# A change to a kernel

A Trainium2 kernel in raw Bass. Each change is traced through the code before it is run; then its result is given, and at the end why.

## The inputs

From the reference program:

~~~python
D_MODEL = 1024
BATCH = 1
SEQ = 1024
DEPTH = 1
GRID_W = 64
N_MEM = 256
HEAD_DIM = 64
NA_HEADS = 8
NA_WIDTH = NA_HEADS * HEAD_DIM
NA_KH = 8
NA_KW = 16
RW_HEADS = 4
RW_WIDTH = RW_HEADS * HEAD_DIM
RW_LORA_W = 64
RW_LORA_A = 64
RW_LORA_G = 128
RW_PROJ = 3 * RW_WIDTH + 2 * RW_LORA_W + 2 * RW_LORA_A + RW_LORA_G
MEM_HEADS = 4
MEM_WIDTH = MEM_HEADS * HEAD_DIM
D_MIX = NA_WIDTH + RW_WIDTH + MEM_WIDTH
P_IN = 3 * NA_WIDTH + RW_PROJ + MEM_WIDTH
MOE_GROUPS = 4
MOE_EXPERTS_PER_GROUP = 4
MOE_EXPERTS = MOE_GROUPS * MOE_EXPERTS_PER_GROUP
MOE_TOP_K = 2
MOE_D_FF = 512
MOE_BLOCK = 128
RMS_EPS = 1e-6
RW_GN_EPS = 64e-5
kernel_name = 'hybrid_natten_rwkv7_hmoe_encoder'
~~~

The reference program's inputs, by name, type and shape:

~~~text
x: float32 [1, 1024, 1024]
mem: float32 [1, 256, 1024]
attn_norm_w: float32 [1, 1024]
w_in: float32 [1, 1024, 2944]
na_q_norm_w: float32 [1, 64]
na_k_norm_w: float32 [1, 64]
na_rpb: float32 [1, 8, 15, 31]
rw_mu_prev: float32 [1, 1152]
rw_mu_next: float32 [1, 1152]
rw_w0: float32 [1, 2, 256]
rw_w2: float32 [1, 2, 64, 256]
rw_a0: float32 [1, 2, 256]
rw_a2: float32 [1, 2, 64, 256]
rw_g2: float32 [1, 128, 256]
rw_k_k: float32 [1, 256]
rw_k_a: float32 [1, 256]
rw_r_k: float32 [1, 4, 64]
rw_ln_w: float32 [1, 256]
rw_ln_b: float32 [1, 256]
mem_norm_w: float32 [1, 1024]
w_mem_kv: float32 [1, 1024, 512]
mem_q_norm_w: float32 [1, 64]
mem_k_norm_w: float32 [1, 64]
w_out: float32 [1, 1024, 1024]
ffn_norm_w: float32 [1, 1024]
moe_w_group: float32 [1, 1024, 4]
moe_b_group: float32 [1, 4]
moe_w_expert: float32 [1, 1024, 16]
moe_b_expert: float32 [1, 16]
moe_w_gate: float32 [1, 16, 1024, 512]
moe_w_up: float32 [1, 16, 1024, 512]
moe_w_down: float32 [1, 16, 512, 1024]
~~~

## The kernel

This version passes the check below. Parts that the changes do not touch are left out, as marked.

~~~python
from contextlib import ExitStack
import math
import concourse.bass as bass
from concourse import mybir
F32 = mybir.dt.float32
I32 = mybir.dt.int32
ALU = mybir.AluOpType
ACT = mybir.ActivationFunctionType
AX = mybir.AxisListType
ds = bass.ds
P = 128
D = 1024
KD = D // P
SEQ = 1024
TT = SEQ // P
# ... lines 16 to 20 left out
NA_PAIRS = 4
# ... lines 22 to 25 left out
CHUNK = 64
NCH = SEQ // CHUNK
NEG = -1.0e30
NG, NE, FF = 4, 16, 512
KF = FF // P
SURE = 2 * SEQ // P
ROW = 64
NOV = 32
# ... lines 34 to 39 stand in the diff
ENTRY = 8
HALF_READ, HALF_WRITE, WEIGHT, ROW_READ, ROW_WRITE = 0, 1, 2, 6, 7
NEXT_HALF = 3
EXPERTS = [NE // NG * g + i for i in range(NE // NG) for g in range(NG)]
RMS_EPS = 1e-6
# ... lines 45 to 55 left out
CCOLS = dict(ident=128, pair_ones=128, ones=128, before=128, fold=64, eps=1, gn_eps=1,
             l_mask_f=384, l_mask_b=384, below=32, iota=64, limits=14, token=8, keys=VCOLS)
# ... lines 58 to 89 left out
UNITS = [(d, p) for d in range(2) for p in range(RW_PAIRS)]
HALVES = [(h, half) for h in range(2) for half in range(2)]
SIDE = 32
def step_chunk(i, d):
    return i if d == 0 else NCH - 1 - i
def bias_background(pool, s, filled):
    neg = s.inp["neg_fill"].rearrange("c d k -> c (d k)")
# ... lines 97 to 137 left out
def projection(nc, s):
    with ExitStack() as c:
        def sb(name, shape):
            return c.enter_context(nc.sbuf_tensor("pj_" + name, shape, F32))
        def sem(name):
            return c.enter_context(nc.semaphore("pj_" + name))
# ... lines 144 to 167 left out
        block = c.enter_context(nc.Block())
# ... lines 169 to 213 left out
        def _(pool):
            pool.wait_ge(row_normed, NORM_TILES)
            assert bias_background(pool, s, bias_filled) == BIAS_FILLS
            for p in range(RW_PAIRS):
                pool.wait_ge(kk_ready, p + 1)
                for d in range(2):
                    pool.wait_ge(taken, (9 if p else 5) + d)
                    if p:
                        pool.wait_ge(round_done, 11 + d)
                        pool.wait_ge(stored[d], 16)
                    pool.tensor_tensor(unit[d][:, :, 2, :], chunks(kk(p)), chunks(a[d]), ALU.mult).then_inc(b_ready, 1)
                for d in range(2):
                    j = 2 * p + d
                    pool.wait_ge(b_ready, j + 1)
                    pool.wait_ge(exped, j + 1)
                    pool.wait_ge(bonus_ready, p + 1)
                    for f in (2, 3):
                        pool.tensor_tensor(unit[d][:, :, f, :], unit[d][:, :, f, :], chunks(cum[d]), ALU.mult).then_inc(unit_ready, 1)
                    pool.wait_ge(unit_ready, 2 * j + 2)
                    pool.wait_ge(scaled, 2 * j + 2)
                    pool.dma_start(s.p_dram[2 * d + p].rearrange("c p k -> p c k"), unit[d][:, :, :, :].rearrange("p c f t -> p c (f t)"))\
                        .then_inc(stored[d], 16)
            for d in range(2):
                pool.wait_ge(stored[d], 32)
        @block.sync
        def _(sp):
# ... lines 240 to 258 left out
            sp.dma_start(kv_w, s.inp["w_mem_kv"].rearrange("(k p) n -> p k n", p=P)).then_inc(kv_in, 16)
            for n in range(MEM_TILES + 2, NORM_TILES):
                load_rows(n)
            for t, col in enumerate(ORDER[:PLAIN_TILES]):
# ... lines 263 to 265 left out
                if t == 1:
                    sp.dma_start(w2, s.inp["rw_w2"].rearrange("d k n -> (d k) n")).then_inc(lora_in, 16)
                    sp.dma_start(a2, s.inp["rw_a2"].rearrange("d k n -> (d k) n")).then_inc(lora_in, 16)
                    sp.dma_start(g2, s.inp["rw_g2"]).then_inc(lora_in, 16)
# ... lines 270 to 299 left out
        def _(pe):
# ... lines 301 to 363 left out
            def item_sums(t):
                n, rows, _ = item(t)
# ... lines 366 to 385 left out
            for t, half in [(0, 0), (1, 0), (0, 1), (1, 1), *((t, half) for t in range(2, C_ALL) for half in range(2))]:
# ... lines 387 to 397 left out
                if t < 2:
                    pe.wait_ge(row_stored, NORM_TILES if half else HALF_READY)
                    if t == 1:
                        pe.wait_ge(values_out if half else keys_out, 2)
# ... lines 402 to 445 left out
        def _(act):
# ... lines 447 to 471 left out
            def gate(p):
                act.wait_ge(round_done, 13 + p)
                act.activation(s.mixT[:, 4 + p, :].rearrange("p (a n) -> p a n", a=2), ps_g[:, :, :], ACT.Copy).then_inc(taken, 1)
# ... lines 475 to 491 left out
            for m in range(2):
                act.activation(s.mv[:, m, :], ps[:, 1, 1, m * 256:(m + 1) * 256], ACT.Copy).then_inc(values_out, 1)
            for t, col in enumerate(ORDER):
                if item(t) is not None:
                    n, rows, _ = item(t)
# ... lines 497 to 514 left out
                if item(t) is not None:
                    n, rows, _ = item(t)
# ... lines 517 to 542 left out
                if t < RW_TILES:
                    act.wait_ge(prepared, 1)
                    act.activation(s.proj[:, col, :], both, ACT.Copy, scale=keep[:, col - C_RW:col - C_RW + 1]).then_inc(out0, 1)
                else:
# ... lines 547 to 556 left out
                    else:
                        act.activation(v_rows[t - PLAIN_TILES] if t >= PLAIN_TILES else s.proj[:, col, :], both, ACT.Copy).then_inc(plain_out, 1)
# ... lines 559 to 580 left out
        def _(dve):
# ... lines 582 to 753 left out
def attention(nc, s):
    with ExitStack() as c:
        def sb(name, shape):
            return c.enter_context(nc.sbuf_tensor(f"at_{name}", shape, F32))
        def sem(name):
            return c.enter_context(nc.semaphore(f"at_{name}"))
        widest = [key_count(MID, R) for R in range(2)]
        padded = [-(-w // HALF_P) * HALF_P for w in widest]
        tables = [sb(f"table{v}", [P, NA_PAIRS, sum(key_count(v, R) for R in range(2))]) for v in range(3)]
# ... lines 763 to 780 left out
        block = c.enter_context(nc.Block())
# ... lines 782 to 799 left out
        def _(sp):
            for i in range(2):
                load_products(sp, s, i)
            sp.wait_ge(s.ring_zeroed, 1)
            for i in range(2):
                load_inverses(sp, s, i)
            n = 0
            for v in (LEFT, RIGHT, MID):
                at = 0
                for R in range(2):
                    keys = key_count(v, R)
                    src = s.bias_dram[v, R].rearrange("(j a) q n -> a q j n", a=2)
                    for h in range(2):
                        p0 = slot(R, h) * HALF_P
                        n += 1
                        sp.wait_ge(scored, n)
                        sp.dma_start(tables[v][p0:p0 + HALF_P, :, at:at + keys], src[h]).then_inc(table_in[v], 16)
                    at += keys
        @block.gpsimd
        def _(pool):
            pool.memset(s.ring[:, :, :, :], 0.0).then_inc(s.ring_zeroed, 1)
            pool.memset(nothing[:, :], 0.0).then_inc(zeroed, 1)
            for R in range(2):
                pool.memset(pr_near[R][:, :, :], 0.0).then_inc(zeroed, 1)
            pool.wait_ge(s.values_stored, 64)
            for i, t in enumerate(COLUMN_ORDER):
                for m, n in enumerate(values(i)):
                    rows = P if m < 4 else HALF_P
                    if i < V_SLOTS:
                        pool.wait_ge(summed, 1 + 4 * i + m)
                    else:
                        pool.wait_ge(summed, len(MEMORY_STEPS) + (i - V_SLOTS + 1) * NA_PAIRS + min(m, NA_PAIRS - 1))
                    pool.indirect_dma_start(out=vring[i % V_SLOTS * 5 + m][0:rows, :], out_offset=None, in_=s.v_dram,
                                            in_offset=bass.IndirectOffsetOnAxis(ap=s.key_rows[0:rows, n:n + 1], axis=0)).then_inc(s.v_in[i % V_SLOTS], 16)
        @block.tensor
        def _(pe):
# ... lines 836 to 854 left out
            def turn(k):
# ... lines 856 to 897 left out
        def _(dve):
# ... lines 899 to 940 left out
        @block.scalar
        def _(act):
            for x in range(N + 2):
                if x < N:
                    for R in range(2):
                        act.wait_ge(biased, 2 * x + R + 1)
                        if x >= 3 and R == 0:
                            act.wait_ge(turned, x - 2)
                        n = keys_of(x, R)
                        act.activation(pr(x, R)[:, x % 3, 0:n], ssb[R][:, x % 2, 0:n], ACT.Exp, bias=nm[:, x % 2, R:R + 1], scale=-1.0,
                                       accum_out=rs[:, x % 3, R:R + 1]).then_inc(exped, 1)
                if x >= 2:
                    k = x - 2
                    act.wait_ge(turned, k + 1)
                    if k >= 2:
                        act.wait_ge(summed, k - 1)
                    cols = BASE[1] + -(-pieces(k, 1) // 2) * HALF_P
                    act.activation(ptb[:, k % 2, :, 0:cols], ps_t[:, :, 0:cols], ACT.Copy).then_inc(pt_ready, 1)
def load_products(sp, s, i):
    for d in range(2):
        src = bass.AP(s.p_dram.tensor, (2 * d * NCH + step_chunk(i, d)) * P * 4 * CHUNK, [[4 * CHUNK, P], [NCH * P * 4 * CHUNK, 2], [1, 4 * CHUNK]])
        sp.dma_start(s.units[i % 3][:, 2 * d:2 * d + 2, :, :].rearrange("p n f t -> p n (f t)"), src).then_inc(s.unit_in[i % 3], 16)
def load_inverses(sp, s, i):
    for q, (h, half) in enumerate(HALVES):
        for d in range(2):
            matrix = ((d * 2 + h) * NCH + step_chunk(i, d)) * 2 + half
            src = bass.AP(s.t_dram.tensor, matrix * SIDE * SIDE, [[SIDE, SIDE], [P * SIDE * SIDE, 2], [1, SIDE]])
            sp.dma_start(s.ring[q * SIDE:(q + 1) * SIDE, i % 4, 2 * d:2 * d + 2, half * SIDE:(half + 1) * SIDE], src).then_inc(s.ring_in[i % 4], 16)
HEADS = [(0, HD), (HD, P)]
def scan(nc, s):
    NU = len(UNITS)
    with ExitStack() as c:
        def sb(name, shape):
            return c.enter_context(nc.sbuf_tensor("sc_" + name, shape, F32))
        def sem(name):
            return c.enter_context(nc.semaphore("sc_" + name))
# ... lines 977 to 979 left out
        lm = room[:, 0:12 * NU * HD].rearrange("p (b n f v) -> p b n f v", b=2, n=NU, f=6)
        room = s.wd[1].rearrange("p k n -> p (k n)")
        wu, st, stp, sq = (room[:, a * HD:b * HD] for a, b in ((0, 4 * NU), (4 * NU, 5 * NU), (5 * NU, 6 * NU), (6 * NU, 6 * NU + 4 * RW_PAIRS)))
        wu = wu.rearrange("p (n f v) -> p n f v", n=NU, f=4)
        st, stp = (t.rearrange("p (n v) -> p n v", n=NU) for t in (st, stp))
        sq = s.sq = sq.rearrange("p (b a n v) -> p b a n v", b=2, a=2, n=RW_PAIRS)
        moment = s.moment
        ps = c.enter_context(nc.psum_tensor("sc_ps", [P, NU, 2, 512], F32))
        W, FIRST, LOW, U, Y, STATE = (HD * n for n in range(6))
        prods, masked, pre_scaled = (sem(n) for n in ("products", "masked", "pre_scaled"))
        w_sum, w_out, first_sum, first_out, low_sum, low_out, u_sum, u_out, y_sum, y_out, s_out = (
            sem(n) for n in ("w_sum", "w_out", "first_sum", "first_out", "low_sum", "low_out", "u_sum", "u_out", "y_sum", "y_out", "s_out"))
        y_summed, y_centred, y_squared, y_spread, y_rooted, y_inverted, y_scaled = (
            sem("y_" + n) for n in ("summed", "centred", "squared", "spread", "rooted", "inverted", "scaled"))
        def final_y(i):
            return yb[:, NCH - 1 - i:i + 1:2 * i + 1 - NCH, :, :]
        nc.all_engine_barrier()
        block = c.enter_context(nc.Block())
# ... lines 998 to 1014 stand in the diff
                load_products(sp, s, i)
# ... lines 1016 to 1025 stand in the diff
                if n == 0:
                    pe.wait_ge(s.unit_in[i % 3], 32 * (i // 3 + 1))
                f = s.units[i % 3]
                if i:
                    pe.wait_ge(masked, (i - 1) * NU + n + 1)
# ... lines 1031 to 1038 left out
            for n in range(NU):
                products(0, n)
            for i in range(NCH):
                f, t_inv, b = s.units[i % 3], s.ring[:, i % 4], i % 2
                for n, (d, p) in enumerate(UNITS):
                    at, ch = i * NU + n, step_chunk(i, d)
                    pe.wait_ge(masked, at + 1)
                    pe.wait_ge(s_out, at + 1)
                    if i:
                        pe.wait_ge(y_out, at - NU + 1)
# ... lines 1049 to 1053 left out
                if i + 1 < NCH:
                    products(i + 1, 0)
                pe.wait_ge(s.ring_in[i % 4], 128 * (i // 4 + 1))
                for n in range(NU):
                    at = i * NU + n
                    pe.wait_ge(w_out, at + 1)
# ... lines 1060 to 1062 left out
                if i + 1 < NCH:
                    products(i + 1, 1)
                for n in range(NU):
                    at = i * NU + n
# ... lines 1067 to 1069 left out
                    mm.then_inc(low_sum, 1)
                if i + 1 < NCH:
                    products(i + 1, 2)
                for n in range(NU):
                    at = i * NU + n
# ... lines 1075 to 1078 left out
                if i + 1 < NCH:
                    products(i + 1, 3)
                for n, (d, p) in enumerate(UNITS):
                    at, ch = i * NU + n, step_chunk(i, d)
# ... lines 1083 to 1089 left out
                    mm.then_inc(y_sum, 1)
        @block.vector
        def _(dve):
            def mask(i, n):
                at = i * NU + n
                dve.wait_ge(prods, at + 1)
                if i >= 2:
                    dve.wait_ge(y_sum, at - 2 * NU + 1)
                dve.tensor_tensor(lm[:, i % 2, n, :, :].rearrange("p f c -> p (f c)"), ps[:, n, 0, 0:6 * HD], s.l_mask[UNITS[n][0]], ALU.mult).then_inc(masked, 1)
            def centre(i):
                at = i - FINAL + 1
                dve.wait_ge(y_out, NU * (i + 1))
                if at > 3:
                    dve.wait_ge(y_centred, 2 * (at - 3))
                dve.tensor_reduce(moment[:, i % 3, MEAN], final_y(i), AX.X, ALU.add).then_inc(y_summed, 1)
# ... lines 1105 to 1108 left out
            def spread(i):
# ... lines 1110 to 1113 left out
                dve.tensor_reduce(moment[:, i % 3, VAR], sq[:, i % 2], AX.X, ALU.add).then_inc(y_spread, 1)
# ... lines 1115 to 1130 left out
            dve.memset(st[:, :, :], 0.0).then_inc(s_out, NU)
            for n in range(NU):
                mask(0, n)
            for i in range(NCH):
# ... lines 1135 to 1138 left out
                for n in range(NU):
                    at = i * NU + n
                    dve.wait_ge(low_sum, at + 1)
# ... lines 1142 to 1145 left out
                for n, (d, p) in enumerate(UNITS):
                    at, ch = i * NU + n, step_chunk(i, d)
                    dve.wait_ge(y_sum, at + 1)
# ... lines 1149 to 1151 left out
                    if i < NCH // 2:
# ... lines 1153 to 1155 left out
        @block.scalar
        def _(act):
# ... lines 1158 to 1169 left out
            def statistics(i):
                if FINAL <= i - 2 < NCH:
                    root(i - 2)
                if FINAL <= i - 1 < NCH:
                    square(i - 1)
            for i in range(NCH):
                for n, (d, p) in enumerate(UNITS):
                    act.wait_ge(s_out, i * NU + n + 1)
                    act.activation(stp[:, n, :], st[:, n, :], ACT.Copy, scale=s.ec[:, n, step_chunk(i, d):step_chunk(i, d) + 1]).then_inc(pre_scaled, 1)
                    act.wait_ge(w_sum, i * NU + n + 1)
                    act.activation(wu[:, n, 0, :], ps[:, n, 1, W:W + HD], ACT.Copy).then_inc(w_out, 1)
                for n in range(NU):
                    act.wait_ge(first_sum, i * NU + n + 1)
                    act.activation(wu[:, n, 1, :], ps[:, n, 1, FIRST:FIRST + HD], ACT.Copy, scale=-1.0).then_inc(first_out, 1)
                for n in range(NU):
                    act.wait_ge(u_sum, i * NU + n + 1)
                    act.activation(wu[:, n, 3, :], ps[:, n, 1, U:U + HD], ACT.Copy, scale=-1.0).then_inc(u_out, 1)
                statistics(i)
MEAN, VAR, ROOT, RATE = range(4)
FINAL = NCH // 2
ATTENTION, RWKV = (0, 1, 2, 3, 6, 7), (4, 5)
EARLY = 2
def out_products(pe, s, t, half, chunks):
    for k in chunks:
        mm = pe.matmul(s.ps_out[:, t % 2, half * 512:(half + 1) * 512], s.mixT[:, k, t * P:(t + 1) * P],
                       s.w_out[:, k, half * 512:(half + 1) * 512], start=(k == ATTENTION[0]), stop=(k == RWKV[-1]))
    return mm
def rwkv_out(nc, s):
    with ExitStack() as c:
        def sem(name):
            return c.enter_context(nc.semaphore("ro_" + name))
# ... lines 1201 to 1203 left out
        summed, centred, squared, spread, rooted, inverted, scaled = (
            sem(n) for n in ("summed", "centred", "squared", "spread", "rooted", "inverted", "scaled"))
        LAST = NCH - 1
        def final_y(i):
# ... lines 1208 to 1213 stand in the diff
                for i in range(NCH):
                    for p0, p1 in HEADS:
                        mm = pe.matmul(pair_ps[p][p0:p1, i * CHUNK:(i + 1) * CHUNK], yb[p0:p1, i, p, :], s.fold[p0:p1, :], start=True, stop=True)
                mm.then_inc(turned, 1)
            def bonus_sums(p):
                pe.wait_ge(stored, p + 1)
# ... lines 1220 to 1226 stand in the diff
                turn(p)
            out_products(pe, s, 0, 1, ATTENTION)
            bonus_sums(0)
            out_products(pe, s, 1, 0, ATTENTION)
            bonus_sums(1)
            out_products(pe, s, 1, 1, ATTENTION)
        @block.scalar
        def _(act):
            act.wait_ge(centred, 2)
            act.activation(s.sq[:, LAST % 2], final_y(LAST), ACT.Square).then_inc(squared, 1)
            for n, i in enumerate((LAST - 1, LAST)):
                act.wait_ge(spread, n + 1)
                act.activation(s.moment[:, i % 3, ROOT], s.moment[:, i % 3, VAR], ACT.Sqrt, bias=s.gn_eps, scale=1.0 / HD).then_inc(rooted, 1)
            for p in range(RW_PAIRS):
                act.wait_ge(turned, p + 1)
                act.activation(yt[:, p, :], pair_ps[p][:, :], ACT.Identity, scale=s.par("ln_w", 2)[:, p:p + 1], bias=s.par("ln_b", 2)[:, p:p + 1]).then_inc(stored, 1)
        @block.vector
        def _(dve):
            def scale(i, count):
                dve.reciprocal(s.moment[:, i % 3, RATE], s.moment[:, i % 3, ROOT]).then_inc(inverted, 1)
                dve.wait_ge(inverted, count)
                dve.tensor_tensor(final_y(i), final_y(i), s.moment[:, i % 3, RATE].unsqueeze(3).to_broadcast([P, 2, RW_PAIRS, HD]), ALU.mult).then_inc(scaled, 1)
            dve.tensor_reduce(s.moment[:, LAST % 3, MEAN], final_y(LAST), AX.X, ALU.add).then_inc(summed, 1)
            dve.wait_ge(summed, 1)
            for side, ch in enumerate((0, LAST)):
                dve.scalar_tensor_tensor(out=yb[:, ch], in0=s.moment[:, LAST % 3, MEAN, side].unsqueeze(2).to_broadcast([P, RW_PAIRS, HD]), scalar=-1.0 / HD,
                                         in1=yb[:, ch], op0=ALU.mult, op1=ALU.add).then_inc(centred, 1)
            dve.tensor_reduce(s.moment[:, (LAST - 1) % 3, VAR], s.sq[:, (LAST - 1) % 2], AX.X, ALU.add).then_inc(spread, 1)
            scale(LAST - 2, 1)
            dve.wait_ge(squared, 1)
            dve.tensor_reduce(s.moment[:, LAST % 3, VAR], s.sq[:, LAST % 2], AX.X, ALU.add).then_inc(spread, 1)
            dve.wait_ge(rooted, 1)
            scale(LAST - 1, 2)
            dve.wait_ge(rooted, 2)
            dve.wait_ge(centred, 2)
            scale(LAST, 3)
            for p in range(RW_PAIRS):
                v = s.proj[:, S_V + p, :]
                dve.wait_ge(bonus, p + 1)
                dve.tensor_tensor(v, pair_ps[p][:, :], v, ALU.mult).then_inc(with_v, 1)
                dve.wait_ge(with_v, p + 1)
                dve.wait_ge(stored, p + 1)
                dve.tensor_tensor(yt[:, p, :], yt[:, p, :], v, ALU.add).then_inc(joined, 1)
                dve.wait_ge(joined, p + 1)
                dve.tensor_tensor(s.mixT[:, 4 + p, :], yt[:, p, :], s.mixT[:, 4 + p, :], ALU.mult)
# ... lines 1272 to 1277 left out
def out_projection_router(nc, s):
    with ExitStack() as c:
        def sb(name, shape, dt=F32):
            return c.enter_context(nc.sbuf_tensor("op_" + name, shape, dt))
        def sem(name):
            return c.enter_context(nc.semaphore("op_" + name))
# ... lines 1284 to 1311 left out
        block = c.enter_context(nc.Block())
# ... lines 1313 to 1316 left out
        def _(sp):
            sp.dma_start(wf[:, :], s.inp["ffn_norm_w"].to_broadcast([P, D])).then_inc(router_in, 16)
            sp.dma_start(wr[:, :, 0:NG], s.inp["moe_w_group"].rearrange("(p k) n -> p k n", p=P)).then_inc(router_in, 16)
            sp.dma_start(wr[:, :, NG:], s.inp["moe_w_expert"].rearrange("(p k) n -> p k n", p=P)).then_inc(router_in, 16)
            sp.dma_start(br[:, 0:NG], s.inp["moe_b_group"].to_broadcast([P, NG])).then_inc(router_in, 16)
            sp.dma_start(br[:, NG:], s.inp["moe_b_expert"].to_broadcast([P, NE])).then_inc(router_in, 16)
            sp.wait_ge(zeroed, 1)
            sp.dma_start(s.tok_dram.rearrange("(p g n) c -> p g (n c)", p=P, n=16),
                         unused[:, :, :].rearrange("p n c -> p (n c)").unsqueeze(1).to_broadcast([P, NE * SLOTS // P // 16, 16 * ENTRY])).then_inc(cleared, 16)
            for load in expert_loads(s, EXPERTS[0], 0, 0):
                load(sp)
            expert_loads(s, EXPERTS[1], 1, 1)[2](sp)
            for t in range(TT):
                if t == TT - 1:
                    sp.wait_ge(done, 2 * TT)
                    for load in expert_loads(s, EXPERTS[1], 1, 1)[0:2]:
                        load(sp)
                sp.wait_ge(normed, 2 * t + 2)
                sp.dma_start(s.h_dram[t * P:(t + 1) * P, :], h[:, t % 2, :]).then_inc(rows_out[t % 2], 16)
                sp.dma_start(out_rows[t], s.x1[:, t, :]).then_inc(s.out_in, 16)
            for u in range(2):
                sp.wait_ge(rows_out[u], 16 * TT // 2)
            sp.wait_ge(scattered, 16 * 2 * TT)
            sp.dma_start(s.idx[:, 0:2, :], tok[0, 0:P, 0:2, :]).then_inc(s.idx_first, 16)
            sp.dma_start(s.idx[:, 2:NG, :], tok[0, 0:P, 2:NG, :]).then_inc(s.idx_rest, 16)
            for i in range(1, NE // NG):
                sp.dma_start(s.idx[:, i * NG:(i + 1) * NG, :], tok[i, 0:P, :, :]).then_inc(s.idx_rest, 16)
        @block.gpsimd
        def _(pool):
            pool.wait_ge(cleared, 16)
            pool.wait_ge(tok_ready, 1)
            for g in range(PAIRS):
                pool.wait_ge(placed, g + 1)
                for t in (2 * g, 2 * g + 1):
                    for k in range(2):
                        pool.indirect_dma_start(out=s.tok_dram, out_offset=bass.IndirectOffsetOnAxis(ap=slot[:, k, t:t + 1], axis=0),
                                                in_=entry[:, t, k, :], in_offset=None).then_inc(scattered, 16)
            pool.wait_ge(s.idx_first, 16)
            for e in range(2):
                expert_rows(s, pool, e)
        @block.tensor
        def _(pe):
# ... lines 1359 to 1373 left out
            def turn(q):
                if q:
                    pe.wait_ge(copied, 2 * q)
                for part in range(2):
                    pe.wait_ge(normed, 2 * q + part + 1)
                    for k in HALF_K[part]:
                        mm = pe.transpose(pt[:, k, :], h[:, q % 2, k * P:(k + 1) * P], s.ident)
# ... lines 1381 to 1386 stand in the diff
                for half in range(2):
                    products(t, half)
                if t >= 2:
                    logits_of(t - 2)
                if t:
                    turn(t - 1)
# ... lines 1393 to 1397 left out
            turn(TT - 2)
# ... lines 1399 to 1401 left out
            turn(TT - 1)
            logits_of(TT - 1)
            ranks(PAIRS - 1)
        @block.vector
        def _(dve):
            count = 0
            def link(ins):
                nonlocal count
                count += 1
                ins.then_inc(step, 1)
                dve.wait_ge(step, count)
            def b3(ap, shape):
                return ap.to_broadcast(shape)
            def first_max(vals, peak, onehot):
                link(dve.tensor_reduce(peak, vals, AX.X, ALU.max))
                link(dve.tensor_tensor(t4[:, :, :], vals, b3(peak.unsqueeze(2), [P, 2, 4]), ALU.is_equal))
                link(dve.scalar_tensor_tensor(out=t4[:, :, :], in0=t4[:, :, :], scalar=-4.0, in1=b3(s.iota[:, 4:8].unsqueeze(1), [P, 2, 4]),
                                              op0=ALU.mult, op1=ALU.add))
                link(dve.tensor_reduce(gmin[:, :], t4[:, :, :], AX.X, ALU.min))
                link(dve.tensor_tensor(onehot, b3(gmin[:, :].unsqueeze(2), [P, 2, 4]), b3(iota4.unsqueeze(1), [P, 2, 4]), ALU.is_equal))
            def choose(g):
                two = slice(2 * g, 2 * g + 2)
                gl, el, oh = lg[:, two, 0:NG], lg[:, two, NG:], s.oh[:, :, two, :]
                first_max(gl, gmax[:, :], goh[:, :, :])
                dve.tensor_tensor(t4b[:, :, :], gl, b3(gmax[:, :].unsqueeze(2), [P, 2, 4]), ALU.subtract).then_inc(shifted, 1)
                link(dve.tensor_tensor(t44[:, :, :, :], el.rearrange("p t (g e) -> p t e g", g=4),
                                       b3(goh[:, :, :].unsqueeze(2), [P, 2, 4, 4]), ALU.mult))
                link(dve.tensor_reduce(sel[:, :, :], t44[:, :, :, :], AX.X, ALU.add))
# ... lines 1430 to 1433 left out
                for k in range(2):
                    link(dve.tensor_tensor(oh[:, k, :, :].rearrange("p t (g e) -> p t g e", g=4),
                                           b3(goh[:, :, :].unsqueeze(3), [P, 2, 4, 4]),
                                           b3(eoh[:, k, :, :].unsqueeze(2), [P, 2, 4, 4]), ALU.mult))
                dve.tensor_tensor(both[:, :, :], oh[:, 0, :, :], oh[:, 1, :, :], ALU.add).then_inc(stacked, 1)
                link(dve.tensor_tensor(t16[:, :, :, :], oh, b3(iota16.unsqueeze(1).unsqueeze(1), [P, 2, 2, NE]), ALU.mult))
                link(dve.tensor_reduce(s.chosen[:, :, two], t16[:, :, :, :], AX.X, ALU.add))
            def weigh(g):
                two = slice(2 * g, 2 * g + 2)
                dve.wait_ge(group_exp, g + 1)
                link(dve.tensor_reduce(den[:, :], t4b[:, :, :], AX.X, ALU.add))
# ... lines 1445 to 1451 left out
            def place(g):
                two = slice(2 * g, 2 * g + 2)
# ... lines 1454 to 1457 left out
                link(dve.tensor_tensor(t16[:, :, :, :], s.oh[:, :, two, :], b3(rank[:, :, :].unsqueeze(1), [P, 2, 2, NE]), ALU.mult))
                link(dve.tensor_reduce(s.rank[:, :, two], t16[:, :, :, :], AX.X, ALU.add))
# ... lines 1460 to 1470 left out
                link(dve.tensor_scalar(entry[:, :, :, col], token, 2.0, None, ALU.mult))
                link(dve.tensor_scalar(entry[:, :, :, col + NEXT_HALF], token, 2.0, 1.0, ALU.mult, ALU.add))
            link(dve.tensor_copy(entry[:, :, :, ROW_READ], token))
            dve.tensor_copy(entry[:, :, :, ROW_WRITE], token).then_inc(tok_ready, 1)
# ... lines 1475 to 1481 stand in the diff
            def norm(t):
                dve.wait_ge(rooted, t + 1)
                dve.reciprocal(st[:, t % 2, 2:3], st[:, t % 2, 1:2]).then_inc(inverted, 1)
                dve.wait_ge(inverted, t + 1)
# ... lines 1486 to 1490 left out
                for part in range(2):
                    k = slice(HALF_K[part][0], HALF_K[part][-1] + 1)
                    dve.scalar_tensor_tensor(out=by_run(h[:, t % 2, :], KD)[:, k, :], in0=interleaved(s.x1[:, t, :], KD)[:, k, :], scalar=st[:, t % 2, 2:3],
# ... lines 1494 to 1523 left out
        @block.scalar
        def _(act):
# ... lines 1526 to 1530 left out
            def square(t):
# ... lines 1532 to 1536 left out
                act.activation(sq[:, :], s.x1[:, t, :], ACT.Square, accum_out=st[:, t % 2, 0:1]).then_inc(summed, 1)
                act.wait_ge(summed, t + 1)
                act.activation(st[:, t % 2, 1:2], st[:, t % 2, 0:1], ACT.Sqrt, bias=s.eps, scale=1.0 / D).then_inc(rooted, 1)
            def copy(q):
                if q >= 2:
                    act.wait_ge(logits, q - 1)
                for part in range(2):
                    act.wait_ge(turned, 2 * q + part + 1)
                    k = slice(HALF_K[part][0], HALF_K[part][-1] + 1)
                    act.activation(hT[:, q % 2, k, :].rearrange("p a b -> p (a b)"), pt[:, k, :].rearrange("p a b -> p (a b)"), ACT.Copy).then_inc(copied, 1)
# ... lines 1547 to 1557 left out
def expert_loads(s, e, g, u):
    def load(dst, name, layout, done):
        rows = s.inp[name].rearrange(layout, p=P)
        rows = rows[e:e + 1] if isinstance(e, int) else rows[ds(e, 1)]
        return lambda eng: eng.dma_start(dst, rows.rearrange("o p k f -> p (o k) f")).then_inc(done, 16)
    return (load(s.wg[g], "moe_w_gate", "e (p k) f -> e p k f", s.wg_in[g]), load(s.wu[g], "moe_w_up", "e (p k) f -> e p k f", s.wu_in[g]),
            load(s.wd[u], "moe_w_down", "e (k p) f -> e p k f", s.wd_in[u]))
# ... lines 1565 to 1567 left out
def experts(nc, s):
    with ExitStack() as c:
        def sb(name, shape, dt=F32):
            return c.enter_context(nc.sbuf_tensor("ex_" + name, shape, dt))
        def sem(name):
            return c.enter_context(nc.semaphore("ex_" + name))
# ... lines 1574 to 1582 left out
        sg = sb("sg", [P, FF])
# ... lines 1584 to 1589 left out
        ovn, ends = (sb(n, [P, NE]) for n in ("ovn", "ends"))
        over = sb("over", [P, NE, OVERS])
        reach = sb("reach", [P, NOV, NE])
        be, first = (sb(n, [P, NOV]) for n in ("be", "first"))
# ... lines 1594 to 1597 left out
        py = c.enter_context(nc.psum_tensor("ex_py", [P, 2, 512], F32))
        wg, wu, wd = s.wg, s.wu, s.wd
        wg_in, wu_in, wd_in = s.wg_in, s.wu_in, s.wd_in
# ... lines 1601 to 1603 left out
        x_turned, x_copied, gated, upped, silu, hidden, h_turned, h_copied, downed, summed = (
            sem(n) for n in ("x_turned", "x_copied", "gated", "upped", "silu", "hidden", "h_turned", "h_copied", "downed", "summed"))
        step, tables, spared, taken = (sem(n) for n in ("step", "tables", "spared", "taken"))
# ... lines 1607 to 1611 left out
        block = c.enter_context(nc.Block())
        def overflow_count(eng):
            eng.wait_ge(tables, 1)
# ... lines 1615 to 1624 left out
        def _(sp):
            sp.wait_ge(s.out_in, 16 * TT)
            for e in range(2, NE):
                for load, used in zip(expert_loads(s, EXPERTS[e], e % GU_SETS, e % 2)[0:2], (gated, upped)):
                    if e >= GU_SETS:
                        sp.wait_ge(used, e - GU_SETS + 1)
                    load(sp)
            def load_weights(b, i, third, turn):
                e = sp.value_load(s.blk[0:1, ds(b, 1)], min_val=0, max_val=NE - 1)
                for load, used in zip(expert_loads(s, e, (NE + turn) % GU_SETS, turn % 2)[0:2], (gated, upped)):
                    sp.wait_ge(used, b + (NE - GU_SETS + 1))
                    load(sp)
            overflow(sp, load_weights)
        @block.gpsimd
        def _(pool):
# ... lines 1640 to 1654 left out
            def entries(b):
                row = pool.value_load(s.blk[0:1, NOV + b:NOV + b + 1], min_val=0, max_val=NE * SLOTS - ROW)
                pool.dma_start(idx_o[0:ROW, b, :], s.tok_dram[ds(row, ROW), :]).then_inc(idx_in, 16)
                pool.dma_start(idx_o[ROW:P, b, 0:NEXT_HALF], s.tok_dram[ds(row, ROW), NEXT_HALF:2 * NEXT_HALF]).then_inc(idx_in, 16)
            def take(b, turn, count):
                pool.tensor_copy(idx_u[:, turn:turn + 1, :], idx_o[:, ds(b, 1), :]).then_inc(taken, 1)
                pool.wait_ge(taken, count)
            def gather(turn):
                u = turn % 2
                pool.indirect_dma_start(out=xo[0:ROW, u, :], out_offset=None, in_=s.h_dram,
                                        in_offset=bass.IndirectOffsetOnAxis(ap=idx_u[0:ROW, turn, ROW_READ:ROW_READ + 1], axis=0)).then_inc(xo_in[u], 16)
# ... lines 1666 to 1673 left out
            for e in range(NE):
# ... lines 1675 to 1679 left out
                if e == 6:
                    pool.wait_ge(tables, 1)
# ... lines 1682 to 1684 left out
                if e == NE - 2:
                    pool.wait_ge(zeroed, 2)
                    pool.wait_ge(idx_in, 32 * NOV)
# ... lines 1688 to 1694 left out
            def rest(b, i, third, turn):
                u = turn % 2
                pool.indirect_dma_start(out=acc_o, out_offset=None, in_=halves,
                                        in_offset=bass.IndirectOffsetOnAxis(ap=idx_u[:, turn, HALF_READ:HALF_READ + 1], axis=0)).then_inc(s.half_in[u], 16)
# ... lines 1699 to 1710 left out
        def _(pe):
# ... lines 1712 to 1725 left out
            def down(e):
                pe.wait_ge(h_copied, e + 1)
                pe.wait_ge(wd_in[e % 2], e // 2 * 16 + 16)
# ... lines 1729 to 1734 left out
                mm.then_inc(downed, 1)
            turn_x(0)
            for e in range(NE):
                u, g = e % 2, e % GU_SETS
                pe.wait_ge(x_copied, e + 1)
                pe.wait_ge(wg_in[g], e // GU_SETS * 16 + 16)
# ... lines 1741 to 1747 left out
                pe.wait_ge(wu_in[g], e // GU_SETS * 16 + 16)
# ... lines 1749 to 1767 left out
            def block_of_rows(b, i, third, turn):
                u, g = turn % 2, (NE + turn) % GU_SETS
                fixed = len(range(g, NE, GU_SETS))
# ... lines 1771 to 1794 left out
                pe.wait_ge(wd_in[u], i * 16 + 16 * (NE // 2 + 1))
# ... lines 1796 to 1801 left out
                mm.then_inc(downed, 1)
            overflow(pe, block_of_rows, n)
        @block.scalar
        def _(act):
            def finish(e):
                act.wait_ge(h_turned, e + 1)
# ... lines 1808 to 1813 stand in the diff
                    expert_loads(s, EXPERTS[e], e % GU_SETS, e % 2)[2](act)
                act.wait_ge(gated, e + 1)
                if e:
                    act.wait_ge(hidden, e)
                act.activation(sg[:, :], pg[:, :], ACT.Silu).then_inc(silu, 1)
# ... lines 1819 to 1836 stand in the diff
            def link(ins):
                nonlocal count
                count += 1
                ins.then_inc(step, 1)
                dve.wait_ge(step, count)
            def b3(ap, shape):
                return ap.to_broadcast(shape)
# ... lines 1844 to 1848 left out
            def finish(e):
                dve.wait_ge(downed, e + 1)
# ... lines 1851 to 1853 left out
                dve.scalar_tensor_tensor(out=y[:, e % 2, :], in0=py[:, :, :].rearrange("p a n -> p (a n)"), scalar=weight[:, e:e + 1], in1=acc[:, e % 2, :], op0=ALU.mult, op1=ALU.add).then_inc(summed, 1)
            def overflow_blocks():
                link(dve.tensor_tensor(over[:, :, :], b3(s.count[:, :].unsqueeze(2), [P, NE, OVERS]), b3(s.limits.unsqueeze(1), [P, NE, OVERS]), ALU.is_gt))
                link(dve.tensor_reduce(ovn[:, :], over[:, :, :], AX.X, ALU.add))
                link(dve.tensor_tensor_scan(ends[:, :], s.ones[:, 0:NE], ovn[:, :], 0.0, ALU.mult, ALU.add))
# ... lines 1859 to 1864 stand in the diff
                link(dve.tensor_reduce(first[:, :], reach[:, :, :], AX.X, ALU.max))
                link(dve.tensor_scalar(be[:, :], be[:, :], float(NE - 1), None, ALU.min))
                link(dve.tensor_copy(s.blk[:, 0:NOV], be[:, :]))
                link(dve.tensor_tensor(first[:, :], s.iota[:, 0:NOV], first[:, :], ALU.subtract))
                link(dve.tensor_scalar(first[:, :], first[:, :], float(ROW), float(P), ALU.mult, ALU.add))
                link(dve.tensor_scalar(first[:, :], first[:, :], float(SLOTS - ROW), None, ALU.min))
                link(dve.scalar_tensor_tensor(out=first[:, :], in0=be[:, :], scalar=float(SLOTS), in1=first[:, :], op0=ALU.mult, op1=ALU.add))
                dve.tensor_copy(s.blk[:, NOV:2 * NOV], first[:, :]).then_inc(tables, 1)
            copy_x(0)
            link(dve.memset(idx_o[:, :, :], 0))
            for e in range(NE):
# ... lines 1876 to 1879 left out
                dve.tensor_tensor(hid[:, :], pu[:, :], sg[:, :], ALU.mult).then_inc(hidden, 1)
# ... lines 1881 to 1896 left out
            def block_of_rows(b, i, third, turn):
                u = turn % 2
# ... lines 1899 to 1904 left out
                dve.wait_ge(downed, b + (NE + 1))
                dve.wait_ge(s.half_in[u], i * 16 + 16)
                dve.scalar_tensor_tensor(out=yo[:, :], in0=py[:, 0, :], scalar=weight_o[:, turn:turn + 1], in1=acc_o, op0=ALU.mult, op1=ALU.add).then_inc(summed_o, 1)
            overflow(dve, block_of_rows)
def hybrid_layer(nc, inp, consts, params, out):
# ... lines 1910 to 1912 left out
    s.inp = inp
# ... lines 1914 to 1918 left out
    s.tok_dram = dram("slot_tokens", (NE * SLOTS, ENTRY), I32)
    s.out = out
    s.p_dram = dram("products", (4, NCH, P, 4 * CHUNK))
    s.a_dram = dram("couplings", (2, P, SIDE * SIDE))
    s.t_dram = dram("inverses", (2, P, SIDE * SIDE))
    top = ExitStack()
    cst = top.enter_context(nc.sbuf_tensor("cst", [P, NCC], F32))
    par = top.enter_context(nc.sbuf_tensor("par", [P, NPC], F32))
# ... lines 1927 to 1930 left out
    s.ident, s.pair_ones, s.ones, s.before, s.fold = (const(n) for n in ("ident", "pair_ones", "ones", "before", "fold"))
    s.eps, s.gn_eps, s.iota, s.limits, s.token, s.keys = (const(n) for n in ("eps", "gn_eps", "iota", "limits", "token", "keys"))
    s.l_mask = [const("l_mask_f"), const("l_mask_b")]
    s.below = const("below")
    with top:
        s.bias_filled = top.enter_context(nc.semaphore("bias_filled"))
        s.out_in = top.enter_context(nc.semaphore("out_in"))
        s.row_written, s.row_in = ([top.enter_context(nc.semaphore(f"{n}{g}")) for g in range(k)] for n, k in (("row_written", NG), ("row_in", 2)))
        s.row_written_o, s.half_in = ([top.enter_context(nc.semaphore(f"{n}{u}")) for u in range(2)] for n in ("row_written_o", "half_in"))
        s.values_stored = top.enter_context(nc.semaphore("values_stored"))
# ... lines 1941 to 1946 stand in the diff
        s.mixT = top.enter_context(nc.sbuf_tensor("mixT", [P, KD, SEQ], F32))
        s.proj = top.enter_context(nc.sbuf_tensor("proj", [P, C_ALL, SEQ], F32))
        s.units = [s.proj[:, t, :].rearrange("p (n f c) -> p n f c", n=len(UNITS), f=4) for t in (S_LW, S_LA, C_ALL - 1)]
        s.ring = s.proj[:, S_LG, :].rearrange("p (u n c) -> p u n c", u=4, n=len(UNITS))
        s.ec = top.enter_context(nc.sbuf_tensor("ec", [P, 4, NCH], F32))
        with ExitStack() as c_mem:
            s.mkT = c_mem.enter_context(nc.sbuf_tensor("mkT", [P, 2, NMEM], F32))
            s.mv = c_mem.enter_context(nc.sbuf_tensor("mv", [P, 2, 256], F32))
            s.key_rows = c_mem.enter_context(nc.sbuf_tensor("key_rows", [P, VCOLS], I32))
            with ExitStack() as c:
                s.hT = c.enter_context(nc.sbuf_tensor("hT", [P, KD, SEQ], F32))
# ... lines 1958 to 1964 stand in the diff
        s.count = top.enter_context(nc.sbuf_tensor("count", [P, NE], F32))
        def weights(ap):
            return ap.rearrange("p a n -> p (a n)").rearrange("p (k f) -> p k f", k=KD)
        wd = top.enter_context(nc.sbuf_tensor("wd", [P, 2, KF, D], F32))
        s.wg = [weights(s.proj[:, 14:18, :]), weights(s.mixT[:, 0:4, :]), weights(s.proj[:, 6:10, :])]
        s.wu = [weights(s.proj[:, 18:22, :]), weights(s.mixT[:, 4:8, :]), weights(s.proj[:, 10:14, :])]
        s.wd = [wd[:, u, :, :] for u in range(2)]
        s.idx = top.enter_context(nc.sbuf_tensor("idx", [P, NE, ENTRY], I32))
        s.expert_x = top.enter_context(nc.sbuf_tensor("expert_x", [P, 2, D], F32))
        s.moment = top.enter_context(nc.sbuf_tensor("moment", [P, 3, 4, 2, RW_PAIRS], F32))
        c_mix = ExitStack()
        s.w_out = c_mix.enter_context(nc.sbuf_tensor("w_out", [P, KD, D], F32))
        scan(nc, s)
        with nc.Block() as block:
            @block.gpsimd
            def _(pool):
                pool.sem_clear(range(s.unit_stored[-1].num + 1, 256))
        s.idx_first, s.idx_rest = (top.enter_context(nc.semaphore(n)) for n in ("idx_first", "idx_rest"))
        s.x_in = [top.enter_context(nc.semaphore(f"x_in{u}")) for u in range(2)]
        s.wg_in, s.wu_in, s.wd_in = ([top.enter_context(nc.semaphore(f"{name}{u}")) for u in range(k)]
                                     for name, k in (("wg_in", GU_SETS), ("wu_in", GU_SETS), ("wd_in", 2)))
# ... lines 1986 to 1990 left out
def constants(np):
# ... lines 1992 to 2005 left out
    for name, before in (("f", lambda a, b: a < b), ("b", lambda a, b: a > b)):
# ... lines 2007 to 2009 left out
    put("iota", np.arange(64)[None, :])
# ... lines 2011 to 2050 left out
~~~

## The check

Each version is built for the chip and then run in the instruction-level simulator with its race detector on. The run must end, and the outputs must be finite and agree with the reference within bounds. A version can fail by a data race, a semaphore race, a deadlock, NaN or inf, wrong values, a read of memory that it has not written, or a refusal by the build. The simulator fills memory that was never written with NaN and refuses most reads of bytes that still belong to an earlier tile.

## Change 1, to the kernel above

~~~diff
--- before.py
+++ after.py
@@ -34,6 +34,7 @@
 TURN = 6
 TURNS = -(-NOV // TURN)
 GU_SETS = 3
+TURNED = NOV // 2 + 2
 COLS = P // ROW
 OVERS = (SEQ - P) // ROW
 SLOTS = 1024
@@ -998,17 +999,9 @@
         @block.sync
         def _(sp):
             def load_piece(n):
-                k, half = n // 2, slice(n % 2 * 512, n % 2 * 512 + 512)
-                if k < KD:
+                if n < 2 * len(ATTENTION):
+                    k, half = ATTENTION[n // 2], slice(n % 2 * 512, n % 2 * 512 + 512)
                     sp.dma_start(s.w_out[:, k, half], s.inp["w_out"][k * P:(k + 1) * P, half]).then_inc(s.w_out_in, 16)
-                else:
-                    t = k - KD
-                    sp.dma_start(s.x1[:, t, half], s.inp["x"][t * P:(t + 1) * P, half]).then_inc(s.x1_in[t // 2], 16)
-            def load_pieces(i):
-                load_piece(2 * (i - 2))
-                if i >= 3:
-                    sp.wait_ge(low_sum, NU * (i - 1))
-                load_piece(2 * (i - 2) + 1)
             for i in range(2, NCH):
                 if i >= 3:
                     sp.wait_ge(y_sum, NU * (i - 2))
@@ -1016,10 +1009,7 @@
                 if i >= 4:
                     sp.wait_ge(u_sum, NU * (i - 3))
                 load_inverses(sp, s, i)
-                load_pieces(i)
-            for i in range(NCH, NCH + 2):
-                sp.wait_ge(y_sum, NU * (i - 2))
-                load_pieces(i)
+                load_piece(i - 2)
         @block.tensor
         def _(pe):
             def products(i, n):
@@ -1208,6 +1198,12 @@
             return yb[:, NCH - 1 - i:i + 1:2 * i + 1 - NCH, :, :]
         block = c.enter_context(nc.Block())
         yb = s.proj[:, 0:2, :].rearrange("p n t -> p (n t)").rearrange("p (c n v) -> p c n v", n=RW_PAIRS, v=HD)
+        @block.sync
+        def _(sp):
+            for k in RWKV:
+                sp.dma_start(s.w_out[:, k, :], s.inp["w_out"][k * P:(k + 1) * P, :]).then_inc(s.w_late_in, 16)
+            for t in range(TT):
+                sp.dma_start(s.x1[:, t, :], s.inp["x"][t * P:(t + 1) * P, :]).then_inc(s.x1_in[t // 2], 16)
         @block.tensor
         def _(pe):
             def turn(p):
@@ -1220,7 +1216,7 @@
                 for half in range(2):
                     mm = pe.matmul(pair_ps[p][:, half * 512:(half + 1) * 512], s.pair_ones, s.proj[:, S_BONUS[p], half * 512:(half + 1) * 512], start=True, stop=True)
                 mm.then_inc(bonus, 1)
-            pe.wait_ge(s.w_out_in, 16 * 2 * KD)
+            pe.wait_ge(s.w_out_in, 16 * 2 * len(ATTENTION))
             out_products(pe, s, 0, 0, ATTENTION)
             pe.wait_ge(scaled, 3)
             for p in range(RW_PAIRS):
@@ -1381,6 +1377,7 @@
                     mm.then_inc(turned, 1)
             def products(t, half):
                 out_products(pe, s, t, half, RWKV if t < EARLY else ATTENTION + RWKV).then_inc(done, 1)
+            pe.wait_ge(s.w_late_in, 16 * len(RWKV))
             for t in range(TT - 1):
                 if t >= 2:
                     pe.wait_ge(added, 2 * (t - 1))
@@ -1475,7 +1472,7 @@
             link(dve.memset(s.count[:, :], 0.0))
             def add(t, half):
                 if half == 0 and t % 2 == 0:
-                    dve.wait_ge(s.x1_in[t // 2], 64)
+                    dve.wait_ge(s.x1_in[t // 2], 32)
                 dve.wait_ge(done, 2 * t + half + 1)
                 x = s.x1[:, t, half * 512:(half + 1) * 512]
                 dve.tensor_tensor(x, s.ps_out[:, t % 2, half * 512:(half + 1) * 512], x, ALU.add).then_inc(added, 1)
@@ -1808,6 +1805,10 @@
                 if e:
                     act.wait_ge(downed, e)
                 act.activation(hT[:, :, :].rearrange("p a b -> p (a b)"), ph[:, :], ACT.Copy).then_inc(h_copied, 1)
+            def load_down(b, turn, free):
+                e = act.value_load(s.blk[0:1, ds(b, 1)], min_val=0, max_val=NE - 1)
+                act.wait_ge(downed, free)
+                expert_loads(s, e, (NE + turn) % GU_SETS, turn % 2)[2](act)
             for e in range(NE):
                 if e >= 2:
                     act.wait_ge(downed, e - 1)
@@ -1819,18 +1820,22 @@
                 if e:
                     finish(e - 1)
             finish(NE - 1)
+            act.wait_ge(tables, 1)
+            load_down(0, 0, NE - 1)
             act.sem_inc(silu_o, 1)
             act.sem_inc(ho_copied, 1)
             def block_of_rows(b, i, third, turn):
-                e = act.value_load(s.blk[0:1, ds(b, 1)], min_val=0, max_val=NE - 1)
-                expert_loads(s, e, (NE + turn) % GU_SETS, turn % 2)[2](act)
+                load_down(b + 1, turn + 1, b + NE)
                 act.wait_ge(gated, b + (NE + 1))
                 act.wait_ge(hidden_o, b + 1)
                 act.activation(sgo[:, :], pg[:, 0:256], ACT.Silu).then_inc(silu_o, 1)
                 act.wait_ge(ho_turned, b + 1)
-                act.wait_ge(downed, b + NE)
                 act.activation(hoT[:, :], ph[:, 0:256], ACT.Copy).then_inc(ho_copied, 1)
             overflow(act, block_of_rows)
+            loads = [act.value_load(s.blk[0:1, 2 * NOV + 1 + u:2 * NOV + 2 + u], min_val=0, max_val=TURNED) for u in range(2)]
+            for u in range(2):
+                act.wait_ge(wd_in[u], loads[u] * 16 + 16 * (NE // 2))
+                act.activation(sg[:, u:u + 1], sg[:, u:u + 1], ACT.Copy)
         @block.vector
         def _(dve):
             count = 0
@@ -1859,6 +1864,12 @@
                 link(dve.tensor_tensor(ovn[:, :], ends[:, :], ovn[:, :], ALU.subtract))
                 link(dve.tensor_copy(s.blk[:, 2 * NOV:2 * NOV + 1], ends[:, NE - 1:NE]))
             def overflow_rows():
+                turns = reach[:, :, :].rearrange("p b e -> p (b e)")
+                for u in range(2):
+                    link(dve.tensor_scalar(turns[:, 0:TURNED], s.iota[:, 0:TURNED], 2.0, u - 1.0, ALU.mult, ALU.add))
+                    link(dve.tensor_tensor(turns[:, 0:TURNED], b3(ends[:, NE - 1:NE], [P, TURNED]), turns[:, 0:TURNED], ALU.is_gt))
+                    link(dve.tensor_reduce(be[:, u:u + 1], turns[:, 0:TURNED], AX.X, ALU.add))
+                link(dve.tensor_copy(s.blk[:, 2 * NOV + 1:2 * NOV + 3], be[:, 0:2]))
                 link(dve.tensor_tensor(reach[:, :, :], b3(ends[:, :].unsqueeze(1), [P, NOV, NE]), b3(s.iota[:, 0:NOV].unsqueeze(2), [P, NOV, NE]), ALU.is_le))
                 link(dve.tensor_reduce(be[:, :], reach[:, :, :], AX.X, ALU.add))
                 link(dve.tensor_tensor(reach[:, :, :], reach[:, :, :], b3(ends[:, :].unsqueeze(1), [P, NOV, NE]), ALU.mult))
@@ -1941,6 +1952,7 @@
         s.ring_zeroed = top.enter_context(nc.semaphore("ring_zeroed"))
         s.unit_in, s.ring_in = ([top.enter_context(nc.semaphore(f"{name}{u}")) for u in range(k)] for name, k in (("unit_in", 3), ("ring_in", 4)))
         s.x1_in = [top.enter_context(nc.semaphore(f"x1_in{n}")) for n in range(TT // 2)]
+        s.w_late_in = top.enter_context(nc.semaphore("w_late_in"))
         s.w_out_in = top.enter_context(nc.semaphore("w_out_in"))
         s.v_in = [top.enter_context(nc.semaphore(f"v_in{u}")) for u in range(V_SLOTS)]
         s.unit_stored = [top.enter_context(nc.semaphore(f"unit_stored{d}")) for d in range(2)]
@@ -1958,7 +1970,7 @@
                 projection(nc, s)
             attention(nc, s)
         s.x1 = s.proj[:, 2:TT + 2, :]
-        s.blk = top.enter_context(nc.sbuf_tensor("blk", [P, 2 * NOV + 1], I32))
+        s.blk = top.enter_context(nc.sbuf_tensor("blk", [P, 2 * NOV + 3], I32))
         s.oh = top.enter_context(nc.sbuf_tensor("oh", [P, 2, TT, NE], F32))
         s.chosen = top.enter_context(nc.sbuf_tensor("chosen", [P, 2, TT], F32))
         s.rank = top.enter_context(nc.sbuf_tensor("rank", [P, 2, TT], F32))
~~~

### Trace

1. The hunks in order:
 - `TURNED = NOV // 2 + 2` = 18.
 - Scan sync: `load_piece(i - 2)` loads only `ATTENTION` chunks of `s.w_out`; the x1 loads, the `low_sum` wait and two trailing trips go.
 - `rwkv_out`: new sync body loads `w_out` chunks 4, 5 (`w_late_in`) and x1 (`x1_in`); the PE wait on `w_out_in` becomes 16*2*6.
 - Router: PE waits `w_late_in` 32; `add` waits `x1_in` at 32.
 - Experts scalar: `load_down` prefetches `wd` one block ahead; a final wait on `wd_in[u]` and a copy on `sg`.
 - Experts vector: two load counts into `blk[65:67]`, using `reach` and `be`.
 - `w_late_in` allocated; `blk` widened to 2*NOV+3 = 67.

2. Scan loads. Trips i = 2..15 give n = 0..13. n = 0 loads chunk 0 half 0; n = 7 loads chunk 3 half 1; n = 11 loads `ATTENTION[5]` = 7 half 1; n = 12, 13 do nothing. That is 12 DMAs, `w_out_in` = 192 = 16*2*6. The PE's wait in `rwkv_out` needs all increments, so no partial count can satisfy it. Out there PE reads only `ATTENTION` chunks, all covered.

3. Removed waits in scan. Does a reload of units or ring lose its guard? `y_sum >= NU*(i-2)` still precedes `load_products` (slot i%3, last used by i-3, whose y sums are the first NU*(i-2)). `u_sum >= NU*(i-3)` still precedes `load_inverses` (slot i%4, last used by i-4). The removed `low_sum` and trailing `y_sum` waits stood only before piece loads. At i = 15: y_sum 52, u_sum 48. Both guards stand.

4. x1 now in `rwkv_out`. `s.x1 = s.proj[:, 2:TT + 2, :]`, tiles 2..9; `yb` is tiles 0..1. Could the new write strike something `rwkv_out` reads, such as `S_V + p` or `S_BONUS[p]`? Those tile numbers are left out. In the before version, x1 rows were written from i = 10 of scan, with units still cycling, and `rwkv_out` read `S_V` and `S_BONUS` later with right values; had they lain in 2..9 the old load would already have destroyed them. Writing later, in a Block after the scan's, only removes older readers. The suspicion closes on that data-flow argument.

5. x1 counts. Two whole-row DMAs per `x1_in[t // 2]`: 32, and `add` waits 32 at t even, half 0, covering both tiles of the pair. The square and the output store follow `add`. All four semaphores match.

6. `w_late_in`: two DMAs, 32; PE waits 32 before its loop, and the first RWKV product is `products(0, 0)` inside that loop. Is the semaphore wiped by `sem_clear(range(s.unit_stored[-1].num + 1, 256))`? It is allocated before `unit_stored`, so its number is lower. It is also incremented only after that clear, provided `rwkv_out` follows; the call line is left out. Either way it survives.

7. Prefetch. `load_down(0, 0, NE - 1)`: `wd[0]` was last read by expert 14, and downed 15 covers it. At b = 0 the load of block 1 goes to `wd[1]`, last read by expert 15; `free` = 16. At b = 5, block 6 with turn 6 goes to `wd[0]`, last read by block 4, whose `downed` is 21 = b + NE. Last trip: the same formula. `TURN = 6` is even, so turn parity equals block parity across groups. The write-after-read is guarded by an increment on the matmul itself.

8. Semaphore meaning of `wd_in`. PE waits `i * 16 + 144`; block 0 is increment 9 of `wd_in[0]`, block 1 increment 9 of `wd_in[1]`, block 2 increment 10 of `wd_in[0]`. A second load on one u is issued only after the earlier block's `downed`, so its increments cannot satisfy the earlier wait. Expert 14's wait for 128 is passed before downed 15.

9. Moved wait. `downed >= b + NE` used to precede the copy to `hoT`; it now sits earlier in the same block via `load_down`. Deadlock? Block b-1's down product needs its weights (issued one block earlier) and its `ho_copied` (already issued by the scalar engine), and PE increments `downed` at the end of its block body. Nothing waits on a later act step. Closed.

10. Index reach. `ds(b + 1, 1)` at b = 31 would read a row start rather than an expert. Can 32 blocks occur? K overflow blocks over m experts need at least 65m + 64K assignments out of 2048, and an expert has at most 14 blocks. m = 2 gives at most 28 by the cap, m = 3 gives K at most 28. So b + 1 is at most 28, where `be` is clipped to 15. Total 0 reads `blk[0]` = 15 and loads harmlessly.

11. Load counts. u = 0 counts total > 2j-1, j = 0..17: total 0 gives 1, 1 gives 1, 2 gives 2, 28 gives 15. u = 1 counts total > 2j: 0, 1, 1, 14. Turns 0..total contain exactly those even and odd members. The final wait is 128 + 16*loads, reachable and complete. The overflow loop is left out; with one body per counted block the totals agree.

12. New vector operations. `turns` takes 18 of 512 columns of `reach`, `iota` has 64, `ends[:, 15:16]` is broadcast. Every instruction is a `link`, so read-after-write is waited for, which the Trainium skill on VectorE requires on one engine. `be` and `reach` are rewritten afterwards by linked operations. `blk[65:67]` precedes the `tables` increment, and act waits `tables`.

13. Final `sg[:, u:u + 1]` copy. Is DVE's last read of `sg` ordered? `finish(NE - 1)` waits `h_turned` 16, which follows `hidden` 16, which follows that read and the silu write. Columns 0 and 1 are disjoint. Closed.

14. Growth is one semaphore and 8 bytes per partition. The riskiest new access is the prefetch into `wd`, closed by `act.wait_ge(downed, free)`. No fault is met; the forecast is a pass, with residual doubt in the unprinted overflow loop.

Verdict before the run: it passes the check (chance of passing: 85 in 100).

### Result

The version passed the check. It also gave the right result on a Trainium2 chip.

## Why change 1 passed

A near version deadlocked:

~~~text
DeadlockException: Deadlock detected!
simulate(): machine quiescent with 6 timeline(s) still parked — deadlock:
  The program has branches, so an instruction said to be still to come may never run.
  Core 0: ACT is stuck at I-12853 (Activation, kernel.py:1838): wd_in0 (Sem236) is 176 and must be >= 192. ACT I-12808 (DMACopy, kernel.py:1559) would have added 16, but ACT has gone past it and it hasn't run.
  Core 0: PL is stuck at I-13242 (EventSemaphore): barrier_Pool_Activation_PE_DVE_SP_gather (Sem96) is 3 and must be >= 4. ACT I-13233 (Drain, just after kernel.py:1838) would add 1, but comes 4 instructions after I-12853, where ACT is stuck.
[cut]
~~~

From that version to this one:

~~~diff
--- before.py
+++ after.py
@@ -1867,5 +1867,5 @@
                 turns = reach[:, :, :].rearrange("p b e -> p (b e)")
                 for u in range(2):
-                    link(dve.tensor_scalar(turns[:, 0:TURNED], s.iota[:, 0:TURNED], 2.0, 2.0 * (u - 1), ALU.mult, ALU.add))
+                    link(dve.tensor_scalar(turns[:, 0:TURNED], s.iota[:, 0:TURNED], 2.0, u - 1.0, ALU.mult, ALU.add))
                     link(dve.tensor_tensor(turns[:, 0:TURNED], b3(ends[:, NE - 1:NE], [P, TURNED]), turns[:, 0:TURNED], ALU.is_gt))
                     link(dve.tensor_reduce(be[:, u:u + 1], turns[:, 0:TURNED], AX.X, ALU.add))
~~~

The most breakable place is the new closing wait, `act.wait_ge(wd_in[u], loads[u] * 16 + 16 * (NE // 2))`. It must name exactly the loads issued, because the extra prefetch has no PE reader.

With T overflow blocks, `load_down` runs once before the loop and once per block, so it loads blocks 0..T. That is T//2 + 1 even and ceil(T/2) odd members. The count uses `2.0, u - 1.0` and `ALU.is_gt`. For u = 0 it counts j with T > 2j - 1, which is T//2 + 1. For u = 1 it counts T > 2j, which is ceil(T/2). Both match for every T.

The near version had `2.0 * (u - 1)`, so u = 0 counted T > 2j - 2, which is ceil(T/2) + 1. That is one too many whenever T is odd; u = 1 was unchanged. Its message fits: `wd_in0` "is 176 and must be >= 192", so 128 + 3*16 arrived against 128 + 4*16 asked, which is T = 5. The parked Pool barrier is a consequence. The DMACopy that ACT "has gone past" is likely a load on a branch not taken.

The deciding rule, from code and message: a semaphore wait must not ask for more than the increments actually issued, or it never ends.

On the data side, `act.wait_ge(downed, free)` keeps the early load off a `wd` slot still being read; removing it was not run.

The trace in hindsight. Step 11 decided it: it counted the even and odd members of blocks 0..T for T = 0, 1, 2 and 28, and matched them to the final wait. Its values 1, 1, 2, 15 and 0, 1, 1, 14 recount correctly. 

Step 4 argued from the earlier version's pass, because the tile numbers are left out; step 6 rested on the numbering of semaphores and an unprinted call, step 10 on the unprinted values of `limits`, and step 11 on the unprinted overflow loop. The pass settles the loop doubt for the block count this input gives, which the near message puts at five; other counts were not run. It also shows no clash of x1 with the bonus and value tiles in this run.

To carry over. When a prefetch runs one block ahead and a closing wait uses a computed load count, recount the loads per buffer for both odd and even block totals, including zero. An offset wrong by one shows only at one parity.
